# A change to a kernel

A Trainium2 kernel in raw Bass. Each change is traced through the code before it is run; then its result is given, and at the end why.

## The inputs

From the reference program:

~~~python
D_MODEL = 1024
BATCH = 1
SEQ = 512
DEPTH = 2
CHUNK = 128
RET_HEADS = 4
RET_QK_DIM = 128
RET_V_DIM = 256
RET_QK_WIDTH = RET_HEADS * RET_QK_DIM
RET_V_WIDTH = RET_HEADS * RET_V_DIM
GMLP_GROUPS = 4
GMLP_WIDTH = D_MODEL
GMLP_GROUP_DIM = GMLP_WIDTH // GMLP_GROUPS
POOL_WINDOWS = (2, 4, 8, 16)
POOL_GROUPS = 4
POOL_WIDTH = D_MODEL
POOL_GROUP_DIM = POOL_WIDTH // POOL_GROUPS
N_BRANCH = 3
BRANCH_WIDTH = D_MODEL
D_FF = 4 * D_MODEL
N_MOD = 6
ROPE_BASE = 10000.0
EPS = 1e-6
SPLITS = (RET_QK_WIDTH, RET_QK_WIDTH, RET_V_WIDTH, RET_V_WIDTH,
          GMLP_WIDTH, GMLP_WIDTH, POOL_WIDTH, N_BRANCH * D_MODEL)
D_IN = 2 * RET_QK_WIDTH + 2 * RET_V_WIDTH + 2 * GMLP_WIDTH + POOL_WIDTH + N_BRANCH * D_MODEL
N_A_LAYERS = DEPTH // 2
N_B_LAYERS = DEPTH - N_A_LAYERS
A_HEADS = 16
A_HEAD_DIM = D_MODEL // A_HEADS
A_QKV_WIDTH = 3 * A_HEADS * A_HEAD_DIM
Q_BLOCK = 128
B_GROUPS = ((128, 1), (512, 4), (2048, 16))
B_N_GROUPS = len(B_GROUPS)
B_HEADS_PER_GROUP = 8
def setup_inputs(seed=0):
    out = dict(first_inputs(seed))
    for name, value in second_inputs(seed + 1).items():
        if name != "x":
            out[name + "_2"] = value
    return out
def setup_inputs(seed=0):
    import zlib
    import numpy as np
    out = dict(_drawn_inputs(seed))
    spreads = {}
    factors = {'norm1': 4.821,
     'norm2': 3.449,
     'bs_gmlp': 2.72,
     'vnorm_gmlp': 8.0,
     'b_pool': 29.19,
     'kv_norm_g_2': 3.232,
     'ffn_conv_b_2': 2.869}
    for name, (base, spread) in spreads.items():
        noise = np.random.default_rng([zlib.crc32(name.encode()), seed]).standard_normal(out[name].shape)
        drawn = base * np.exp(spread * noise) if base else spread * noise
        out[name] = __import__('jax').numpy.asarray(drawn.astype(out[name].dtype))
    for name, factor in factors.items():
        out[name] = (out[name] * factor).astype(out[name].dtype)
    return out
~~~

## The kernel

This version passes the check below. Parts that the changes do not touch are left out, as marked.

~~~python
from contextlib import ExitStack, contextmanager
import numpy as np
import concourse.bass as bass
from concourse import mybir
F32 = mybir.dt.float32
F32R = mybir.dt.float32r
I32 = mybir.dt.int32
ACT = mybir.ActivationFunctionType
ALU = mybir.AluOpType
AX = mybir.AxisListType
P = 128
S = 512
D = 1024
KT = D // P
TT = S // P
LAYERS = 2
# ... lines 17 to 19 left out
SLABS = (8, 8, 6)
# ... lines 21 to 25 left out
TILE = KT * P
# ... lines 27 to 35 left out
FFN2_TILES = 2 * sum(SLABS) + 8 * len(SLABS)
TILES = LAYERS * LAYER_TILES + (16 + 8 + 8 + FFN2_TILES) + (12 + 12 + 12 + 4 + FFN2_TILES)
C_ID, C_ONES, C_FOLD, C_CAUSAL, C_EDGE = 0, P, 2 * P, 3 * P, 4 * P
# ... lines 39 to 50 left out
    def next(self, k=1):
        self.n += k
        return self.value()
def span(i, n):
    return slice(i, i + n) if isinstance(i, int) else bass.ds(i, n)
def at(i):
    return slice(i, i + 1) if isinstance(i, int) else bass.ds(i, 1)
# ... lines 58 to 68 left out
def build(nc, stream, first, xT, cvec, pos, consts, decay, tables, vec1, ws, bs, vec2, wf, outT):
    with ExitStack() as ctx:
        def sb(name, shape, dt=F32):
            return ctx.enter_context(nc.sbuf_tensor(name, shape, dt))
        def sem(name):
            return ctx.enter_context(nc.semaphore(name))
        raw = sb("raw", [P, RING, TILE])
        hi = sb("hi", [P, RING, TILE], F32R)
        lo = sb("lo", [P, RING, TILE], F32R)
        x = sb("x", [P, KT, S])
        with nc.sbuf_tensor("hH", [P, KT, S], F32R) as hH, nc.sbuf_tensor("hL", [P, KT, S], F32R) as hL:
            pass
        hF = sb("hF", [P, 2 * KT * S])
        with nc.sbuf_tensor("yH", [P, KT, S], F32R) as yH, nc.sbuf_tensor("yL", [P, KT, S], F32R) as yL:
            pass
        yF = sb("yF", [P, 2 * KT * S])
        with nc.sbuf_tensor("halved", [P, 3 * KT, S], F32R) as halved:
            pass
        act3 = sb("act3", [P, 3 * KT, S])
        halfB, halfA, halfM = halved[:, KT:2 * KT], halved[:, 0:KT], halved[:, 2 * KT:3 * KT]
        A, B, M = act3[:, 0:KT], act3[:, KT:2 * KT], act3[:, 2 * KT:3 * KT]
        st = sb("st", [P, 4, S])
        with nc.sbuf_tensor("tabR", [P, 4, S], F32R) as tabR:
            pass
        tab = sb("tab", [P, 3072])
        with nc.sbuf_tensor("scrR", [P, 1280], F32R) as scrR:
            pass
        scr = sb("scr", [P, 1280])
        cst = sb("cst", [P, C_ALL])
        v1 = sb("v1", [P, LAYERS * V_ALL])
# ... lines 99 to 108 left out
        pb = ctx.enter_context(nc.psum_tensor("pb", [P, 8, S], F32))
# ... lines 110 to 112 left out
        wsT = scr[:, 0:512].rearrange("p (g t) -> p g t", g=4)
        bsb = scr[:, 512:1024].rearrange("p (g t) -> p g t", g=4)
        ident, fold = cst[:, C_ID:C_ID + P], cst[:, C_FOLD:C_FOLD + 16]
        zT = tab[:, 0:S]
        rows = tab[:, S:2 * S]
# ... lines 118 to 127 left out
        sqH = lambda h: yL[:, h % 2]
        sqL = lambda h: yL[:, 2 + h % 2]
        sumH, sumL, root_sq = halved[:, 4], halved[:, 5], act3[:, 7]
# ... lines 131 to 133 left out
        lower, upper = slice(0, 64), slice(64, P)
        KaL = halved[:, 2 * KT:3 * KT]
# ... lines 136 to 160 left out
        row_cols = lambda it: slice(P, 3 * P) if it == 1 else slice(0, (it + 1) * P)
        A_BLOCKS = [(j, hp) for j in range(TT) for hp in range(2)]
# ... lines 163 to 176 left out
        def bias_B(hp, half):
            if hp and not half:
                return scr[:, 2 * S:2 * S + 256]
# ... lines 180 to 186 left out
        def out_B(p):
            at = 8 + 2 * (p % 2)
            return yF[:, at * S:(at + 1) * S], yF[:, (at + 1) * S:(at + 2) * S]
        OUTS = [(0, n, 2) for n in range(0, KT, 2)] + [(1, n, 2) for n in range(0, KT - 2, 2)] + [(1, KT - 2, 1), (1, KT - 1, 1)]
        HALF = (slice(0, S // 2), slice(S // 2, S))
# ... lines 192 to 197 stand in the diff
                return yF[:, n * TILE:(n + 1) * TILE]
            return act3[:, KT + 2 * (n - 8):KT + 2 * (n - 8) + 2].rearrange("p a s -> p (a s)")
        wfHL = scrR[:, 2 * S:2 * S + KT * 32].rearrange("p (k n) -> p k n", k=KT)
        midH, midL = halved[:, KT:2 * KT], halved[:, 2 * KT:3 * KT]
        gain2 = sb("gain2", [P, 8])
# ... lines 203 to 212 left out
        tile_done = sem("tile_done")
        half_full = sem("half_full")
        token_full = sem("token_full")
        bank_free = sem("bank_free")
        st_free = sem("st_free")
        setup_in = sem("setup_in")
        pos_in = sem("pos_in")
        vec_in = sem("vec_in")
        tab_in = sem("tab_in")
# ... lines 222 to 227 stand in the diff
        fold_in = sem("fold_in")
        vec1_in = sem("vec1_in")
        half_squares = sem("half_squares")
        mod_ready = sem("mod_ready")
        xr_ready = sem("xr_ready")
# ... lines 233 to 257 left out
        y_ready = sem("y_ready")
# ... lines 259 to 307 left out
        r_copied = sem("r_copied")
# ... lines 309 to 327 left out
        def _(sp):
# ... lines 329 to 336 left out
            sp.dma_start(scr[:, 0:S].bitcast(I32), pos).then_inc(pos_in, 16)
# ... lines 338 to 367 left out
        def _(pool):
            pool.dma_start(v1[:], vec1).then_inc(vec1_in, 16)
            pool.dma_start(v2[:], vec2).then_inc(vec_in, 16)
            banks, layers, vecs, sq, osq, osr, lr = Count(4), Count(), Count(), Count(), Count(), Count(), Count()
# ... lines 372 to 410 left out
            for k in range(POOL_RESTS):
                if k < RING:
                    pool.wait_ge(hi_ready, k + 1)
                    pool.tensor_tensor(lo[:, k], raw[:, k], hi[:, k].bitcast(F32), ALU.subtract)
# ... lines 415 to 418 left out
            for l in range(LAYERS):
                pool.wait_ge(layer_done, layers.next())
                pool.dma_start(scr[:, 0:512], ws[span(l, 1)].rearrange("a p c -> (a p) c")).then_inc(ws_in, 16)
                pool.dma_start(scr[:, 512:1024], bs[span(l, 1)].to_broadcast([P, 512])).then_inc(ws_in, 16)
# ... lines 423 to 434 left out
                banks.next(16)
                sum_squares()
                if l < LAYERS - 1:
# ... lines 438 to 440 left out
                banks.next(LAYER_BANKS - 16)
            pool.wait_ge(layer_done, 1 + LAYERS)
# ... lines 443 to 451 left out
            pool.wait_ge(y_ready, 56 * LAYERS + 8)
            pool.dma_start(dist, tables[:, 0:2 * S]).then_inc(dist_in, 16)
            sum_all(split=True)
            sum_all()
            banks.next(24 + 8 + FFN2_TILES)
            pool.wait_ge(bank_free, banks.next(12))
# ... lines 458 to 463 stand in the diff
                if p:
                    pool.wait_ge(b_row_max, 4 * p)
                for hp in range(2):
                    for g, (half, at) in enumerate(((0, 0), (1, 0), (1, P))):
                        w = 256 if g == 0 else P
# ... lines 469 to 473 left out
            banks.next(12)
# ... lines 475 to 477 left out
        def _(pe):
            tiles, banks = Count(4), Count()
# ... lines 480 to 485 left out
            def three(out, whi, wlo, ahi, alo, first, last):
                pe.matmul(out, whi, ahi, start=first, stop=False)
                pe.matmul(out, whi, alo, start=False, stop=False)
                return pe.matmul(out, wlo, ahi, start=False, stop=last)
            def tile_T(s, aH, aL, ks=KT, ready=None, ada=False, between={}):
                pe.wait_ge(lo_ready, tiles.next(5 if ada and s == 3 else 1))
                pe.wait_ge(bank_free, banks.next())
                for k in range(ks):
# ... lines 494 to 497 left out
                    w = slice(k * P, (k + 1) * P)
                    ins = three(pb[:, s], hi[:, s, w], lo[:, s, w], aH[:, k], aL[:, k], k == 0, k == ks - 1)
                ins.then_inc(tile_done, 1)
            def first_T(aH, aL, ready, ks=KT, between={}):
                for k in range(ks):
                    if k in between:
                        between[k]()
                    w = slice(k * P, (k + 1) * P)
# ... lines 506 to 509 left out
                    for s in range(3):
                        if k == 0:
                            pe.wait_ge(lo_ready, tiles.next())
                            pe.wait_ge(bank_free, banks.next())
                        pe.matmul(pb[:, s], hi[:, s, w], aH[:, k], start=k == 0, stop=False)
                        pe.matmul(pb[:, s], lo[:, s, w], aH[:, k], start=False, stop=False)
# ... lines 516 to 523 left out
            def tiles_T(n, aH, aL, ready, ks=KT, peel=False, ada=False, between={}):
# ... lines 525 to 528 left out
                with repeat(pe, n // RING, {tiles: RING + 4 * ada, banks: RING}):
                    for s in range(RING):
                        tile_T(s, aH, aL, ks, ready if s == 0 else None, ada)
            def spread_c():
                for k in range(KT):
                    ins = pe.matmul(pb[:, 6 + k // 4, k % 4 * P:(k % 4 + 1) * P], cs[:, 1, k:k + 1].to_broadcast([P, P]),
                                    ident, start=True, stop=True)
# ... lines 536 to 542 left out
            def tiles_N(groups, aH, aL, ada=False):
                with repeat(pe, groups, {tiles: RING + 4 * ada, banks: RING}):
                    for s in range(RING):
                        pe.wait_ge(lo_ready, tiles.next(5 if ada and s == 3 else 1))
                        for t in range(TT):
                            if s == 0:
                                pe.wait_ge(bank_free, banks.next())
                            for kk in range(2):
                                k = 2 * s + kk
                                w, a = slice(kk * S, (kk + 1) * S), slice(t * P, (t + 1) * P)
                                pe.matmul(pb[:, t], aH[:, k, a], hi[:, s, w], start=k == 0, stop=False)
                                pe.matmul(pb[:, t], aL[:, k, a], hi[:, s, w], start=False, stop=False)
                                ins = pe.matmul(pb[:, t], aH[:, k, a], lo[:, s, w], start=False, stop=k == KT - 1)
                            if s == RING - 1 and t < TT - 1:
                                ins.then_inc(token_full, 1)
                        ins.then_inc(tile_done, 1)
            def keep_busy(n, bank=7):
                for _ in range(n):
                    pe.matmul(pb[:, bank, 0:P], ident, ones, start=True, stop=True)
            def column_sums(k, first, last):
                for t in range(TT):
                    ins = pe.matmul(pb[:, 4, t:t + 1], A[:, k, t * P:(t + 1) * P], ones[:, 0:1],
                                    start=first and t == 0, stop=last and t == TT - 1)
# ... lines 566 to 573 left out
            def spread_rows():
                pe.wait_ge(rs_ready, rs.next())
                for t in range(TT):
                    ins = pe.matmul(pb[:, 5, t * P:(t + 1) * P], stat[:, 8 + t:9 + t].to_broadcast([P, P]), ident,
# ... lines 578 to 592 left out
            def first_tiles():
# ... lines 594 to 601 left out
                pe.wait_ge(bank_free, banks.next(RING))
# ... lines 603 to 608 left out
                on(0, lo, hH, (0,))
# ... lines 610 to 612 left out
                on(1, lo, hH, (0,))
# ... lines 614 to 620 left out
                on(0, lo, hH, (1,))
                on(1, lo, hH, (1,))
# ... lines 623 to 625 left out
                on(2, lo, hH, two)
# ... lines 627 to 634 left out
                for k in range(3):
                    on(k, lo, hH, (2,))
                rounded_in(3)
                on(3, hi, hH, four_of)
                on(3, lo, hH, three_of)
# ... lines 640 to 643 left out
                on(4, lo, hH, three_of)
                pe.wait_ge(lo_ready, tiles.next())
                for k in range(5):
                    on(k, lo, hH, (3,))
# ... lines 648 to 650 left out
                for k in range(5, KT - 1):
                    rounded_in(k)
                    on(k, hi, hH, four_of)
                    on(k, lo, hH, four_of)
# ... lines 655 to 658 left out
                for s in two:
                    on(k, hi, hH, (s,))
                    on(k, lo, hH, (s,))
                pe.wait_ge(h_ready, 1)
                for s in four_of:
                    if s >= 2:
                        on(k, hi, hH, (s,))
                        on(k, lo, hH, (s,))
                    pe.matmul(pb[:, s], hi[:, s, k * P:], hL[:, k], start=False, stop=True).then_inc(tile_done, 1)
            def second_tiles():
                pe.wait_ge(hi_ready, RING + 1)
                for k in range(KT):
                    w = slice(k * P, (k + 1) * P)
                    pe.matmul(pb[:, RING], hi[:, 0, w], hH[:, k], start=k == 0, stop=False)
                    pe.matmul(pb[:, RING], hi[:, 0, w], hL[:, k], start=False, stop=False)
                for s in range(RING):
                    pe.wait_ge(lo_ready, tiles.next())
                    for k in range(KT):
                        w = slice(k * P, (k + 1) * P)
                        if s == 0:
                            ins = pe.matmul(pb[:, RING], lo[:, s, w], hH[:, k], start=False, stop=k == KT - 1)
                        else:
                            ins = three(pb[:, RING + s], hi[:, s, w], lo[:, s, w], hH[:, k], hL[:, k],
                                        k == 0, k == KT - 1)
                    ins.then_inc(tile_done, 1)
            def upper_tiles(aH, aL):
                for s in range(RING):
                    pe.wait_ge(lo_ready, tiles.next())
                    for k in range(KT):
                        w = slice(k * P, (k + 1) * P)
                        ins = three(pb[:, RING + s], hi[:, s, w], lo[:, s, w], aH[:, k], aL[:, k], k == 0, k == KT - 1)
# ... lines 690 to 712 left out
            def last_tiles_halved(aH, aL):
                for s in (2, 3):
                    pe.wait_ge(lo_ready, tiles.next())
                    pe.wait_ge(bank_free, banks.next())
# ... lines 717 to 728 left out
            def final_tiles(aH, aL, ks):
                for s in (1, 2, 3):
                    pe.wait_ge(lo_ready, tiles.next())
                    pe.wait_ge(bank_free, banks.next())
                    half_tile(s, s, aH, aL, HALF[0], ks=ks).then_inc(half_full, 1)
                pe.wait_ge(bank_free, banks.value(-1))
# ... lines 735 to 737 left out
            def first_tiles_halved(h0):
                for half, c in enumerate(HALF):
                    for k in range(KT):
# ... lines 741 to 746 left out
                        for s in range(3):
                            if half == k == 0:
                                pe.wait_ge(lo_ready, tiles.next())
                                pe.wait_ge(bank_free, banks.next())
# ... lines 751 to 796 left out
            for l in range(LAYERS):
# ... lines 798 to 835 left out
                banks.next(RING)
# ... lines 837 to 839 left out
                pe.wait_ge(bank_free, banks.value(-4))
# ... lines 841 to 865 left out
                def mix_tile(n):
                    pe.wait_ge(mix_free, mix.next())
                    for t in range(TT):
# ... lines 869 to 880 left out
                for g in range(4):
                    pe.wait_ge(lo_ready, tiles.next())
                    pe.wait_ge(bank_free, banks.next(2))
                    pe.wait_ge(half_ready, half_k.next(2))
                    for e in range(2):
                        for k in range(2):
                            w = slice(k * 256 + e * P, k * 256 + (e + 1) * P)
                            ins = three(pb[:, (2 * g + e) % 4], hi[:, g, w], lo[:, g, w],
# ... lines 889 to 902 left out
                with repeat(pe, 3, {tiles: 16, banks: 16, y_k: 8}):
                    tiles_T(8, yH, yL, (y_ready, y_k.value()))
                    y_k.next(8)
                    tiles_T(8, hH, hL, None)
                if l < LAYERS - 1:
                    for n in range(6):
                        tile_T(n % RING, yH, yL, ready=None if n else (y_ready, y_k.value()))
                    last_tiles_halved(yH, yL)
                else:
                    tiles_T(8, yH, yL, (y_ready, y_k.value()))
                y_k.next(8)
            def conv_ffn(mean_at, last=False):
                h0 = h_k.value()
                h_k.next(8)
                for j, n in enumerate(SLABS):
                    if j == 0:
                        tiles_T(2 * n, yH, yL, (h_ready, h0), peel=True, between={mean_at: late_mean})
                    else:
                        tiles_T(2 * n, yH, yL, None)
                    if last and j == len(SLABS) - 1:
                        first_T(midH, midL, (y_ready, y_k.value()), n)
                        tile_T(0, midH, midL, n)
                        final_tiles(midH, midL, n)
                    else:
                        tiles_T(8, midH, midL, (y_ready, y_k.value()), ks=n, peel=True)
# ... lines 928 to 940 left out
            for t in range(TT):
# ... lines 942 to 947 left out
            for t in range(TT):
# ... lines 949 to 952 left out
            def row_unit(u):
                p, its = u // 3, ROW_UNITS[u % 3]
                for it in its:
                    w = (it + 1) * P
                    for hp in range(2):
                        n = 2 * u + hp
                        a = slice(hp * 64, hp * 64 + 64)
                        if n >= 4 and it == its[0]:
                            pe.wait_ge(row_max, n - 3)
                        pe.matmul(pb[:, 4 + n % 4, row_cols(it)], halved[a, p, it * P:(it + 1) * P], halved[a, 8 + p, 0:w],
                                  start=True, stop=False)
                    for hp in range(2):
                        n = 2 * u + hp
                        a = slice(hp * 64, hp * 64 + 64)
# ... lines 967 to 971 left out
            def row_maxima():
                pe.wait_ge(row_max, 2 * N_ROW_UNITS)
                for it in range(TT):
                    ins = pe.matmul(pb[0:16, 7, it * P:(it + 1) * P], mcol[:, it * 16:(it + 1) * 16], ident,
                                    start=True, stop=True)
                ins.then_inc(max_full, 1)
            for g in range(2):
                for s in range(RING):
                    pe.wait_ge(lo_ready, tiles.next())
                    for t in range(TT):
                        if s == 0:
                            pe.wait_ge(bank_free, banks.next())
                        for kk in range(2):
                            k = 2 * s + kk
                            w, a = slice(kk * S, (kk + 1) * S), slice(t * P, (t + 1) * P)
                            pe.matmul(pb[:, t], hH[:, k, a], hi[:, s, w], start=k == 0, stop=False)
                            pe.matmul(pb[:, t], hL[:, k, a], hi[:, s, w], start=False, stop=False)
                            ins = pe.matmul(pb[:, t], hH[:, k, a], lo[:, s, w], start=False, stop=k == KT - 1)
                        if t == TT - 1:
# ... lines 991 to 993 left out
                        if g == s == t == 0:
                            pe.wait_ge(c_neg, 1)
                            for b in range(TT):
                                ins = pe.matmul(pb[0:16, 5, b * P:(b + 1) * P], negc[:, b * 16:(b + 1) * 16], ident,
# ... lines 998 to 1008 left out
            def scores_A(p):
                halfs = [slice(q * 64, q * 64 + 64) for q in range(2)]
                def outs(j):
                    return [pb[:, a_bank(p, q, j), a_col(j):a_col(j) + S - j * P] for q in range(2)]
                def products(j):
                    ks = slice(j * P, (j + 1) * P)
                    for e, (kt, qt) in enumerate(((halved[:, 8 + p], halved[:, p]), (halved[:, 8 + p], yH[:, p]),
                                                  (KaL[:, p], halved[:, p]))):
# ... lines 1017 to 1023 left out
                for j in range(TT):
# ... lines 1025 to 1028 left out
                    elif j < 2:
                        pe.wait_ge(bank_free, banks.value(-1 - j))
# ... lines 1031 to 1035 left out
            def values_A(p):
# ... lines 1037 to 1042 left out
                for n, (j, hp) in enumerate(A_BLOCKS):
                    pe.wait_ge(sT_masked, 8 * p + n + 1)
                    ins = pe.matmul(pb[:, pv_bank(p, hp), j * P:S], block_A(p, j)[:, hp * 64:hp * 64 + P], probsA(p, hp, j),
                                    start=j == 0, stop=j == TT - 1)
                    if j == TT - 1:
# ... lines 1048 to 1051 left out
                    scores_A(p + 1)
                values_A(p)
            y_base = [y_k.value()]
            tiles_T(8, hH, hL, (y_ready, y_base[0]), peel=True)
            y_k.next(8)
            conv_ffn(4)
# ... lines 1058 to 1066 stand in the diff
            pair_of = (slice(0, 64), slice(64, 128))
            def row_item(p, c):
                i, qs = 4 * p + c, slice(c * P, (c + 1) * P)
                if c == 0:
                    pe.wait_ge(b_hi, p + 1)
                if i >= 2:
                    pe.wait_ge(b_row_max, i - 1)
                ks = slice((c - 1) * P, (c + 1) * P) if c else qs
                o = slice(0 if c else P, 256)
# ... lines 1076 to 1082 left out
            def max_rows():
                pe.wait_ge(b_row_max, 16)
                for half in range(2):
                    for c in range(TT):
                        m = 32 * half + 8 * c
                        ins = pe.matmul(pb[0:8, 6 + half, c * P:(c + 1) * P], mcol[:, m:m + 8], ident,
                                        start=True, stop=True)
                ins.then_inc(b_max_full, 1)
            def scores_B(U):
# ... lines 1092 to 1094 left out
                if U in (1, 2):
                    pe.wait_ge(bank_free, banks.value(-2 * U))
# ... lines 1097 to 1110 left out
            def values_B(U):
# ... lines 1112 to 1117 left out
                for hp in range(2):
                    out = pb[:, 4 + 2 * (p % 2) + hp]
                    pe.wait_ge(bT_exp, 2 * U + hp + 1)
                    for j in range(b_width(u) // P):
                        o = by_residue(out)[:, j] if u >= 2 else out[:, (j + u) * P:(j + u + 1) * P]
                        ins = pe.matmul(o, block_B(p, g, j)[:, hp * 64:hp * 64 + P], probs_B(u, hp)[:, j * P:(j + 1) * P],
# ... lines 1124 to 1140 stand in the diff
                            ins.then_inc(token_full, 1)
                        slot = 16 * g + 4 * s + t
                        if slot in B_ITEMS_AT:
                            p, c = B_ITEMS_AT[slot]
                            row_item(p, c)
                            row_item(p, c + 1)
                        if slot == B_MAX_AT:
                            max_rows()
                        if slot == B_FIRST_AT:
                            scores_B(0)
            for U in range(1, B_UNITS + 2):
                if U < B_UNITS:
                    scores_B(U)
                if U >= 2:
# ... lines 1155 to 1161 stand in the diff
                pe.wait_ge(bank_free, banks.next(2))
                for e in range(2):
                    for k in range(3):
                        slice_B(s, e, k)
            pe.wait_ge(y_ready, y_k.value() + 4)
            y_k.next(4)
# ... lines 1168 to 1176 stand in the diff
                ins.then_inc(tile_done, 1)
            conv_ffn(5, last=True)
            final_mean(1)
            assert tiles.n == TILES + 4, (tiles.n, TILES)
        @block.scalar
        def _(act):
# ... lines 1183 to 1187 left out
            def tick(s, static=None, ada=False):
# ... lines 1189 to 1196 left out
                act.activation(hi[:, s], raw[:, s], ACT.Copy).then_inc(hi_ready, 1)
# ... lines 1198 to 1226 left out
            def token_wait(t):
                if t < TT - 1:
# ... lines 1229 to 1231 left out
            def tiles_N(groups, drain, ada=False):
                def body(i):
                    for s in range(2 * RING if ada else RING):
                        tick(s, ada=ada and s < RING)
                    for t in range(TT):
# ... lines 1237 to 1246 left out
            def to_x_halved(shift, peel=False):
# ... lines 1248 to 1255 left out
                for n in range(KT - 1):
                    if n or not peel:
                        tick(n % RING)
                    if n:
                        square_of(n - 1, slice(0, S))
# ... lines 1261 to 1278 left out
            def to_late(dst, gain, double=False, second=None):
                def work(k):
                    act.wait_ge(x_added, xa.next())
                    act.activation(dst[:, k], x[:, k], ACT.Identity, bias=0.0, scale=gain[:, k:k + 1]).then_inc(h_rounded, 1)
# ... lines 1283 to 1285 left out
                    if second is not None:
                        act.activation(yH[:, k], x[:, k], ACT.Identity, bias=0.0, scale=second[:, k:k + 1]
# ... lines 1288 to 1290 left out
            def wide_rows():
                tick(0)
                act.wait_ge(late_added, la.next())
                act.activation(sumH, A[:, 0], ACT.Copy).then_inc(late_rounded, 1)
                act.wait_ge(summed, sums.next())
                act.activation(rows, pb[:, 5], ACT.Abs_reciprocal_sqrt, bias=epsc, scale=-2.0)
                act.drain()
                act.activation(root_sq, rows, ACT.Square).then_inc(rooted, 1)
# ... lines 1299 to 1306 left out
            spreads = Count(4 * LAYERS - 1)
            def late_rows(double=False):
# ... lines 1309 to 1314 left out
                act.activation(rows, pb[:, 5], ACT.Copy).then_inc(r_copied, 1)
# ... lines 1316 to 1333 left out
            def first_hi(s):
                split.next()
                act.wait_ge(landed[s], land[s].next(16))
                act.activation(hi[:, s], raw[:, s], ACT.Copy).then_inc(hi_ready, 1)
# ... lines 1338 to 1356 left out
                def drain(i, s):
                    to_st(s, func=ACT.Identity if s % 2 else ACT.Sigmoid)
                tiles_T(16, drain, ada=ada)
            of, means, oa = Count(1), Count(), Count()
            for l in range(LAYERS):
                def drain_to(first, func):
                    def drain(i, s):
                        act.activation(act3[:, at(i * RING + s + first), :], pb[:, s:s + 1], func
                                       ).then_inc(bank_free, 1)
                    return drain
                def drain_tok(first, func):
                    def drain(i, t):
                        act.activation(act3[:, bass.ds(i + first + 2 * t, 1), :], pb[:, t:t + 1], func
                                       ).then_inc(bank_free, 1)
                    return drain
                tiles_T(8, lambda i, s: None, uses_st=False, peel=True)
                tiles_N(2, drain_tok(8, ACT.Copy))
                def head_out(h):
                    for e in range(2):
                        o = pb[:, 2 + 2 * (h % 2) + e]
                        act.wait_ge(o_full, of.next())
                        act.activation(A[:, h + 4 * e], o, ACT.Copy)
# ... lines 1379 to 1387 left out
                def rounded_sum(h):
                    act.wait_ge(osq_added, oa.next())
                    act.activation(sqH(h), Osq[h % 2][:, 0:S], ACT.Copy).then_inc(osq_rounded, 1)
# ... lines 1391 to 1409 left out
                for n in range(KT):
# ... lines 1411 to 1413 left out
                    act.wait_ge(y_ready, l * 56 + (8 + n + 1))
                    act.activation(A[:, n], pb[:, s], ACT.Copy).then_inc(bank_free, 1)
# ... lines 1416 to 1429 left out
                if l < LAYERS - 1:
# ... lines 1431 to 1435 left out
            def conv_ffn(layer):
                wide_rows()
                first = 0
                for j, n in enumerate(SLABS):
# ... lines 1440 to 1445 left out
                    for i in range(2 * n):
# ... lines 1447 to 1457 left out
                        if i % 2 == 0 and m:
                            act.wait_ge(product, pr.next())
                            act.activation(midH[:, m - 1], A[:, 2 * (m - 1) % RING], ACT.Copy).then_inc(product_hi, 1)
                    gate(n - 1)
                    first += n
                    if j < len(SLABS) - 1:
# ... lines 1464 to 1466 left out
            def split_hi(first):
                for n in range(8):
# ... lines 1469 to 1473 left out
                    act.activation(halved[:, first + n], st[:, s], ACT.Copy).then_inc(qk_hi, 1)
            split_hi(0)
            act.wait_ge(f_full, 1)
            act.activation(zT[0:32], pb[0:32, 4], ACT.Copy).then_inc(zT_ready, 1)
# ... lines 1478 to 1485 left out
            for g in range(2):
                for s in range(RING):
                    tick(s)
                if g:
                    act.wait_ge(max_full, 1)
                    for a in (0, 64):
                        act.activation(mRow[a:a + 16], pb[0:16, 7], ACT.Copy, scale=-1.0).then_inc(max_row, 1)
                    done.next(RING)
                for t in range(2 if g else TT):
# ... lines 1495 to 1498 left out
                    src = pb[:, t].rearrange("p (q a e) -> p q a e", q=4, a=2)
                    r = r_tok[:, t:t + 1]
                    if g == 0:
                        act.activation(values_into(0, 4, t), src, ACT.Identity, bias=0.0, scale=r)
                    else:
                        act.activation(values_into(4, 3, t), src[:, 0:3], ACT.Identity, bias=0.0, scale=r)
                        act.activation(values_into(7, 1, t), src[:, 3:4], ACT.Identity, bias=0.0, scale=r)
# ... lines 1506 to 1514 left out
            def values_out_A(p):
                o, l = out_A(p)
                act.wait_ge(pv_full, 2 * (p + 1))
                if p >= 2:
                    act.wait_ge(y_ready, y_seen + p - 1)
                for hp in range(2):
                    a = slice(hp * 64, hp * 64 + 64)
                    b = slice(64 - hp * 64, P - hp * 64)
                    act.activation(l[a], pb[b, pv_bank(p, hp)], ACT.Copy).then_inc(pv_out, 1)
                    act.activation(o[a], pb[a, pv_bank(p, hp)], ACT.Copy).then_inc(pv_out, 1)
            y_seen = 56 * LAYERS
            exps_A(0)
            for p in range(A_HEADS // 2):
                if p + 1 < A_HEADS // 2:
                    exps_A(p + 1)
                values_out_A(p)
            late_tiles(to_late(yH, v2[:, W_FFN:W_FFN + 8]), ACT.Abs_reciprocal_sqrt)
# ... lines 1532 to 1537 stand in the diff
                for a in (0, 64):
                    act.activation(cRow[a:a + 8], pb[0:8, 6], ACT.Copy, scale=-1.0).then_inc(b_max_row, 1)
                    act.activation(mRow[a:a + 8].rearrange("p (r b) -> p r b", r=4), by_residue(pb[0:8, 6]), ACT.Copy,
                                   scale=-1.0).then_inc(b_max_row, 1)
            def operands(p):
                act.drain()
# ... lines 1544 to 1547 left out
                for n in range(6):
                    act.activation(hi_B(n), act3[:, 12 * (n // 3) + 4 * (n % 3) + p], ACT.Copy)
                act.drain().then_inc(b_hi, 1)
            for g in range(3):
# ... lines 1552 to 1558 left out
                for t in range(TT):
                    token_wait(t)
                    src = pb[:, t].rearrange("p (q a e) -> p q a e", q=4, a=2)
                    r = (r_resid if g else r_tok)[:, t:t + 1]
                    act.activation(values_into_B(0, 3, g, t), src[:, 0:3], ACT.Identity, bias=0.0, scale=r)
                    act.activation(values_into_B(3, 1, g, t), src[:, 3:4], ACT.Identity, bias=0.0, scale=r)
# ... lines 1565 to 1572 left out
            def values_out_B(p):
                o, l = out_B(p)
                if p >= 2:
                    act.wait_ge(y_ready, y_seen + 8 + sum(SLABS) + 8 + p - 1)
                for hp in range(2):
                    a, b = slice(hp * 64, hp * 64 + 64), slice(64 - hp * 64, P - hp * 64)
                    act.wait_ge(b_pv_full, 8 * p + 7 + hp)
                    act.activation(l[a], pb[b, 4 + 2 * (p % 2) + hp], ACT.Copy).then_inc(b_pv_out, 1)
                    act.activation(o[a], pb[a, 4 + 2 * (p % 2) + hp], ACT.Copy).then_inc(b_pv_out, 1)
# ... lines 1582 to 1587 left out
            work = to_late(yH, v2[:, W_FFN + 8:W_FFN + 16])
# ... lines 1589 to 1606 left out
            for n in range(KT - 3):
                tick(n % RING, TILES - KT + n)
                if n:
                    final_square(n - 1, slice(0, S))
            final_square(KT - 4, slice(0, S))
# ... lines 1612 to 1616 left out
        def _(dve):
# ... lines 1618 to 1633 left out
            def tick(s, static=None, ada=None, width=TILE):
# ... lines 1635 to 1643 left out
                dve.tensor_tensor(lo[:, s, 0:width], raw[:, s, 0:width], hi[:, s, 0:width].bitcast(F32), ALU.subtract
# ... lines 1645 to 1692 left out
            def halves(src, dH, dL, by=1):
                dve.tensor_copy(dH, src)
                dve.drain()
                dve.tensor_tensor(dL, src, dH.bitcast(F32), ALU.subtract)
                dve.drain().then_inc(y_ready, by)
# ... lines 1698 to 1736 left out
            def kv_rest(k):
                g = W_KV + k
                dve.wait_ge(kv_rounded, kvs.next())
                dve.scalar_tensor_tensor(yL[:, k], x[:, k], v2[:, g:g + 1], yH[:, k].bitcast(F32), ALU.mult,
                                         ALU.subtract).then_inc(y_ready, 1)
# ... lines 1742 to 1760 left out
            def add_halved(gate, gain, shift, peel=False):
# ... lines 1762 to 1777 left out
                for n in range(KT - 2):
# ... lines 1779 to 1781 left out
                    add(n, n % RING, slice(0, S)).then_inc(bank_free, 1)
# ... lines 1783 to 1951 left out
            for l in range(LAYERS):
# ... lines 1953 to 2051 left out
                def pool_tile(n):
                    g, src, cur = n // 2, A[:, n], A[:, n]
                    turns = [scr[:, 0:S], scr[:, S:2 * S]]
                    for j in range(g + 1):
                        d, dst = 2 ** j, turns[j % 2]
# ... lines 2057 to 2062 left out
                    dst = turns[(g + 1) % 2]
# ... lines 2064 to 2122 left out
            def conv_ffn(layer):
# ... lines 2124 to 2126 left out
                dve.scalar_tensor_tensor(rows, root_sq, 1.5, rows, ALU.add, ALU.mult)
                dve.drain()
                first = 0
                for j, n in enumerate(SLABS):
# ... lines 2131 to 2136 left out
                    for i in range(2 * n):
# ... lines 2138 to 2140 left out
                        dve.tensor_tensor(st[:, s], pb[:, s], rows, ALU.mult).then_inc(bank_free, 1)
# ... lines 2142 to 2147 left out
                        if i % 2 and m:
# ... lines 2149 to 2151 left out
                            dve.drain().then_inc(y_ready, 1)
# ... lines 2153 to 2166 left out
                    if j < len(SLABS) - 1:
# ... lines 2168 to 2190 left out
            def tiles_split(scale, hi_at, dst):
                def rest(n):
                    dve.wait_ge(qk_hi, hs.next())
                    dve.tensor_tensor(dst[:, n], st[:, n % RING], halved[:, hi_at + n].bitcast(F32), ALU.subtract)
                for n in range(8):
# ... lines 2196 to 2200 left out
                    dve.scalar_tensor_tensor(st[:, s], pb[:, s], scale, rows, ALU.mult, ALU.mult).then_inc(bank_free, 1)
# ... lines 2202 to 2208 left out
            dve.wait_ge(r_copied, rc.next())
            tiles_split(0.125, 0, yH)
            dve.wait_ge(z_full, 1)
            for t in range(TT):
# ... lines 2213 to 2246 left out
            for t in (2, 3):
# ... lines 2248 to 2251 left out
                src = pb[:, t].rearrange("p (q a e) -> p q a e", q=4, a=2)
                for first, q in ((4, slice(0, 3)), (7, slice(3, 4))):
                    dve.tensor_scalar(values_into(first, q.stop - q.start, t), src[:, q], r_tok[:, t:t + 1], None, ALU.mult)
# ... lines 2255 to 2269 left out
            late_tiles(lambda k: late_rest(k, yH, yL, v2[:, W_FFN:W_FFN + 8]))
# ... lines 2271 to 2274 left out
            dve.wait_ge(r_copied, rc.next())
            for n in range(24):
# ... lines 2277 to 2281 left out
                if n % 12 < 4:
                    dve.scalar_tensor_tensor(act3[:, n], pb[:, s], scale, rows, ALU.mult, ALU.mult).then_inc(bank_free, 1)
                else:
                    dve.scalar_tensor_tensor(act3[:, n].rearrange("p (r b) -> p r b", r=4), by_residue(pb[:, s]), scale,
                                             by_residue(rows), ALU.mult, ALU.mult).then_inc(bank_free, 1)
# ... lines 2287 to 2291 left out
            def max_item(p, c):
# ... lines 2293 to 2295 left out
                for hp in range(2):
                    for half in range(2):
                        o = slice(0 if c else P, 256) if half == 0 else slice(256, 512)
# ... lines 2299 to 2302 left out
            def max_rows():
                dve.wait_ge(b_max_full, 1)
                m = scr[0:8, 0:S]
# ... lines 2306 to 2318 left out
            def output(p, part):
                o, l = out_B(p)
                if part < 2:
                    dve.wait_ge(b_pv_out, 4 * (p + 1))
                    a = slice(part * 256, part * 256 + 256)
                    dve.reciprocal(l[:, a], l[:, a])
                    dve.drain()
                else:
                    dve.tensor_tensor(l, o, l, ALU.mult)
                    dve.drain()
                    halves(l, yBH[:, p], yBL[:, p])
            for g in range(3):
                for s in range(RING):
                    tick(s)
                    for t in range(TT):
# ... lines 2334 to 2347 left out
            output(B_PAIRS - 2, 2)
            for part in range(3):
                output(B_PAIRS - 1, part)
            dve.wait_ge(bank_free, drained.value())
            tick(0)
            for s in range(RING):
# ... lines 2354 to 2360 stand in the diff
                for n in ((), (0, 1), (), range(2, KT))[s]:
                    late_rest(n, yH, yL, v2[:, W_FFN + 8:W_FFN + 16])
            tick(0)
            conv_ffn(1)
            def last_add(n, bank, c):
                ins = dve.tensor_tensor(x[:, n, c], pb[:, bank, c], x[:, n, c], ALU.add)
# ... lines 2367 to 2380 left out
            for n in range(KT - 3):
                tick(n % RING, TILES - KT + n)
                dve.wait_ge(tile_done, done.next())
                last_add(n, n % RING, slice(0, S)).then_inc(bank_free, 1)
# ... lines 2385 to 2440 left out
def kernel(**inputs):
# ... lines 2442 to 2446 left out
    for l in range(LAYERS):
# ... lines 2448 to 2452 left out
        own, late = ada[l], ada[(l + 1) % LAYERS]
# ... lines 2454 to 2460 left out
    def conv_ffn(l):
        up, down, at = tiles_t(a["ffn_w_up_2"][l]), a["ffn_w_down_2"][l], 0
        for n in SLABS:
# ... lines 2464 to 2476 left out
    vec1 = np.concatenate([columns(a[n][l]) for l in range(LAYERS) for n in (
# ... lines 2478 to 2482 left out
    data = {
# ... lines 2484 to 2488 left out
        "ws": np.ascontiguousarray(a["ws_gmlp"].transpose(0, 3, 1, 2).reshape(LAYERS, P, 512)),
        "bs": a["bs_gmlp"].reshape(LAYERS, 512),
# ... lines 2491 to 2499 left out
~~~

## The check

Each version is built for the chip and then run in the instruction-level simulator with its race detector on. The run must end, and the outputs must be finite and agree with the reference within bounds. A version can fail by a data race, a semaphore race, a deadlock, NaN or inf, wrong values, a read of memory that it has not written, or a refusal by the build. The simulator fills memory that was never written with NaN and refuses most reads of bytes that still belong to an earlier tile. The race detector takes semaphore waits and drains, with what follows from them, as order. Queue order serves between TensorE's matmuls and transposes, except in the row-tile case below; on another engine it does not order a compute instruction's write after an earlier compute instruction's read, whatever the distance. It also counts as data races, when nothing orders them, two engines on one PSUM bank and 32-partition quadrant, reads included; two matmuls from different row tiles of one tiling mode into one bank and quadrant; and two Pool instructions in which different Q7 cores both read or both write the same 16 partitions, the cores being counted from each operand's start partition. A wait on an engine's compute instruction covers its earlier compute instructions. Most reads of SBUF or PSUM bytes last written under another tensor's name are refused, padding included.

## Change 1, to the kernel above

~~~diff
--- before.py
+++ after.py
@@ -192,6 +192,7 @@
         B_PAIRS, B_UNITS = 4, 16
         yBH, yBL = halved[:, 12:16], halved[:, 16:20]
         by_residue = lambda a: a.rearrange("p (b r) -> p r b", r=4)
+        yrH, yrL = halved[:, 0:KT], halved[:, KT:2 * KT]
         c_all = pb[:, 6:8]
         def first_at(n):
             if n < 8:
@@ -222,6 +223,8 @@
         ws_ready = sem("ws_ready")
         layer_done = sem("layer_done")
         c_act = sem("c_act")
+        y_turned = sem("y_turned")
+        r_turned = sem("r_turned")
         c_in = sem("c_in")
         x_in = [sem(f"x_in{n}") for n in range(4)]
         freq_in = sem("freq_in")
@@ -458,6 +461,11 @@
             for area, n in ((hF, 42), (stF, 6)):
                 pool.memset(area[:, 0:n * 192].rearrange("p (b e) -> p b e", e=192)[:, :, 64:128], 1.0)
             pool.drain().then_inc(b_ones, 1)
+            pool.wait_ge(y_ready, 56 * LAYERS + 8 + sum(SLABS) + 8)
+            for k in range(KT):
+                for src, dst in ((yH, yrH), (yL, yrL)):
+                    pool.tensor_copy(dst[:, k].rearrange("p (r b) -> p r b", r=4), by_residue(src[:, k]))
+            pool.drain().then_inc(y_turned, 1)
             pool.wait_ge(dist_in, 16)
             pool.wait_ge(bank_free, banks.next(12))
             for p in range(B_PAIRS):
@@ -1058,9 +1066,9 @@
             h0 = h_k.value()
             h_k.next(8)
             tiles_T(12, hH, hL, (h_ready, h0), peel=True, between={4: late_sums, 7: late_spread})
-            pe.wait_ge(r_copied, 2)
+            pe.wait_ge(r_turned, 1)
             for t in range(TT):
-                ins = pe.matmul(pb[:, 4, t:t + 1], rows[:, t:S:4], ident[:, 0:1], start=t == 0, stop=t == TT - 1)
+                ins = pe.matmul(pb[:, 4, t:t + 1], scr[:, S + t * P:S + (t + 1) * P], ident[:, 0:1], start=t == 0, stop=t == TT - 1)
             ins.then_inc(resid_full, 1)
             tiles_T(12, yH, yL, (y_ready, y_k.value()))
             y_k.next(8)
@@ -1124,17 +1132,20 @@
                                         start=u == j == 0, stop=u == j == 3)
                     ins.then_inc(b_pv_full, 1)
             for g in range(3):
+                if g == 1:
+                    pe.wait_ge(y_turned, 1)
                 for s in range(RING):
                     pe.wait_ge(lo_ready, tiles.next())
                     for t in range(TT):
                         if s == 0:
                             pe.wait_ge(bank_free, banks.next())
-                        a = slice(t, S, 4) if g else slice(t * P, (t + 1) * P)
+                        a = slice(t * P, (t + 1) * P)
+                        vH, vL = (yrH, yrL) if g else (yH, yL)
                         for kk in range(2):
                             k, w = 2 * s + kk, slice(kk * S, (kk + 1) * S)
-                            pe.matmul(pb[:, t], yH[:, k, a], hi[:, s, w], start=k == 0, stop=False)
-                            pe.matmul(pb[:, t], yL[:, k, a], hi[:, s, w], start=False, stop=False)
-                            ins = pe.matmul(pb[:, t], yH[:, k, a], lo[:, s, w], start=False, stop=k == KT - 1)
+                            pe.matmul(pb[:, t], vH[:, k, a], hi[:, s, w], start=k == 0, stop=False)
+                            pe.matmul(pb[:, t], vL[:, k, a], hi[:, s, w], start=False, stop=False)
+                            ins = pe.matmul(pb[:, t], vH[:, k, a], lo[:, s, w], start=False, stop=k == KT - 1)
                         if t == TT - 1:
                             ins.then_inc(tile_done, 1)
                         elif s == RING - 1:
@@ -1155,7 +1166,7 @@
                     values_B(U - 2)
             def slice_B(s, e, k):
                 w = slice((4 * e + k) * P, (4 * e + k + 1) * P)
-                return three(pb[:, (2 * s + e) % 4], hi[:, s, w], lo[:, s, w], yBH[:, k], yBL[:, k], k == 0, k == 3)
+                return three(pb[:, 2 * s + e], hi[:, s, w], lo[:, s, w], yBH[:, k], yBL[:, k], k == 0, k == 3)
             pe.wait_ge(y_ready, y_k.value() + 3)
             for s in range(2):
                 pe.wait_ge(lo_ready, tiles.next())
@@ -1168,9 +1179,9 @@
             for s in range(2):
                 slice_B(s, 0, 3)
                 slice_B(s, 1, 3).then_inc(tile_done, 1)
+            banks.next(4)
             for s in range(2, RING):
                 pe.wait_ge(lo_ready, tiles.next())
-                pe.wait_ge(bank_free, banks.next(2))
                 for e in range(2):
                     for k in range(4):
                         ins = slice_B(s, e, k)
@@ -1532,6 +1543,8 @@
             conv_ffn(0)
             late_tiles(to_late(hH, v2[:, W_MIX + 8:W_MIX + 16], second=v2[:, W_KV:W_KV + 8]))
             late_rows()
+            act.activation(scr[:, S:2 * S].rearrange("p (r b) -> p r b", r=4), by_residue(pb[:, 5]), ACT.Copy
+                           ).then_inc(r_turned, 1)
             tiles_T(24, lambda i, s: None, uses_st=False, peel=True)
             def max_rows():
                 act.wait_ge(b_max, 1)
@@ -2354,7 +2367,7 @@
                 dve.wait_ge(tile_done, done.next())
                 for n in (2 * s, 2 * s + 1):
                     drained.next()
-                    dve.tensor_tensor(x[:, n], pb[:, n % 4], x[:, n], ALU.add).then_inc(bank_free, 1)
+                    dve.tensor_tensor(x[:, n], pb[:, n], x[:, n], ALU.add).then_inc(bank_free, 1)
                     dve.drain().then_inc(x_added, 1)
                 if s + 1 < RING:
                     tick(s + 1)
~~~

### Trace

1. The diff, hunk by hunk.
 - `yrH, yrL = halved[:, 0:KT], halved[:, KT:2 * KT]`: new names for `halved` columns 0-7 and 8-15.
 - New semaphores `y_turned` and `r_turned`.
 - Pool: after the ones memset, a wait for `y_ready`, 16 `tensor_copy` from `yH`/`yL` into `yrH`/`yrL`, and a drain that raises `y_turned`.
 - PE: waits `r_turned` 1 instead of `r_copied` 2, and takes its stationary from `scr[:, S + t*P : ...]` instead of `rows[:, t:S:4]`.
 - PE value tiles: g = 1 waits `y_turned`; g = 1, 2 read `yrH`/`yrL` contiguously.
 - PE output projection: bank `2 * s + e` (0-7) instead of modulo 4; two `bank_free` waits become `banks.next(4)`.
 - ACT: copies bank 5, turned, into `scr[:, S:2S]` and raises `r_turned`.
 - DVE: adds from `pb[:, n]` instead of `pb[:, n % 4]`.

2. Which bytes are `yrH` and `yrL`? `halved` is opened as `[P, 3 * KT, S]` F32R and closed with `pass`; then `act3 = sb("act3", [P, 3 * KT, S])` takes the same size at once. Further evidence is that `midH` is `halved[:, KT:2 * KT]`, and that `A`, `B`, `M` and `halfA`, `halfB`, `halfM` pair two names over one area. Column c of `halved` is column c of `act3`. So the Pool writes `act3` columns 0 to 15, 2048 bytes per column per partition.

3. What lives in `act3` in that phase? DVE drains the 24 query and key tiles with `for n in range(24):` and `dve.scalar_tensor_tensor(act3[:, n], pb[:, s], scale, rows, ...)`, or the rearranged form for `n % 12 >= 4`. Trip n = 0 writes column 0, n = 12 writes column 12, n = 23 writes column 23. All 24 columns are used. A reader is ACT's `operands(p)`: `act.activation(hi_B(n), act3[:, 12 * (n // 3) + 4 * (n % 3) + p], ACT.Copy)`. For p = 0 it reads columns 0, 4, 8, 12, 16, 20; for p = 3 it reads 3, 7, 11, 15, 19, 23. Columns 0-15 therefore stay live at least until the operands of the last pair are made, during or after the value phase.

4. When does the Pool write? Its preceding wait is `pool.wait_ge(bank_free, banks.next(12))`, before the memsets of `hF`, which covers the first 12 drains (columns 0-11). Then it needs `y_ready` at 56 * 2 + 8 + 22 + 8 = 150. The 22 are the FFN products and the last 8 are `kv_rest(0..7)`, each raising `y_ready` by 1. The next wait on `bank_free`, `pool.wait_ge(bank_free, banks.next(12))`, which covers drains 12-23, stands after the copies and the `y_turned` drain. So nothing on the Pool orders the copies after DVE's drains of n = 12..15.

5. Could DVE's drains n = 12..15 be ordered after the Pool instead? DVE waits on tile completion from PE there. PE's key tiles are `tiles_T(12, yH, yL, (y_ready, y_k.value()))`, which wait on `y_ready`, not on `y_turned`. The first PE wait on `y_turned` is at g = 1 of the value loop, after all 24 query and key tiles have been issued and four value tiles besides. No drained lines need the Pool's copies. The reverse direction fails too: reaching 150 needs only `kv_rest`, whose results the key tiles consume, so it precedes the drain of n = 12.

6. Run the copies. k = 0 writes columns 0 and 8; k = 4 writes columns 4 and 12; k = 7 writes 7 and 15. DVE writes columns 12, 13, 14, 15 from the first four key tiles. Column 12 is written by Pool trip k = 4 (`yrL[:, 4]`) and by DVE trip n = 12, with neither step 4 nor step 5 giving an order. That is a write-write race on SBUF between two engines.

7. Is the damage confined to that? No. Columns 0-11 were written by DVE with queries scaled by `rows`; the Pool replaces them, ordered after the drains. `operands(0)` on ACT then reads columns 0, 4, 8 as `act3` while the bytes were last written as `halved`, which the simulator refuses, and the values would be wrong queries anyway. That read needs all query and key drains for its pair, including n = 20, so it follows the conflict of step 6.

8. Row turn: ACT's `by_residue(pb[:, 5])` puts row position 4b + r at r * 128 + b. PE formerly took `rows[:, t:S:4]`, position 4b + t; now columns S + t*128 + b hold the same values. `r_turned` 1 follows the `scr` write on ACT, so the new PE read has its writer, under the name `scr`. The two operands are both fp32. Where `dist` lies is in left-out lines, so its overlap with `scr` is not decided here.

9. Value matmuls: `yrH[:, k, t*P:(t+1)*P]` after the turn has residue t in order, equal to the old `slice(t, S, 4)`. The g = 1 wait on `y_turned` 1 is met by the drain, which waits for the engine's copies. The indexing is sound; only the storage is not.

10. Projection banks: `2 * s + e` gives 0, 1 / 2, 3 / 4, 5 / 6, 7. Banks 4-7 last held `values_B` outputs, read by ACT in `values_out_B`. PE passes `pe.wait_ge(y_ready, y_k.value() + 4)` first, and DVE's `output(p, part)` raises that after `b_pv_out` at 4 * (p + 1), so ACT's reads are finished. DVE reads `pb[:, n]` with n = 2s, 2s + 1, the same banks, after `tile_done`. `banks.next(4)` keeps the old total of 2 + 2. This place closes.

11. Forecast. The new Pool copies share `act3` columns 12-15 with DVE's key-tile drains, unordered on every schedule. That conflict is met ahead of the refused or wrong read by `operands`, which comes later. A data race on SBUF is the expected first failure.

Verdict before the run: it fails with a data race (chance of passing: 3 in 100).

### Result

The version failed with a data race.

~~~text
RaceCondition: Single-core race (core 0)
WRITE(act3) without proper synchronization with prior op WRITE(halved) which is Pool instruction #172, but this WRITE is only synchronized with Pool instructions through #160.
Prior Instruction I-563 :  PL TensorCopy out=[dt.float32r@halved_set+6144:[[12288, 128], [1, 512]]] in=[dt.float32r@yL_set+2048:[[4096, 128], [1, 4], [4, 128]]] 
Current Instruction I-19735 : DVE TensorScalarPtr wait:S[tile_done]>=461 out=[dt.float32@act3_set+6144:[[12288, 128], [1, 512]]] in=[dt.float32@pb_set:[[4096, 128], [1, 512]], 1, dt.float32@tab_set+512:[[3072, 128], [1, 512]]] op0=AluOpType.mult reverse0=False op1=AluOpType.mult reverse1=False apply_transpose=False is_tensor_scalar_addr=False is_scalar_tensor_tensor=True is_tensor_tensor_scan=False negate_second_output=False  update:S[bank_free]++1
~~~

## Trying a fix

Step 6 found it: offset 6144 is column 12, so I-563 is the copy `yrL[:, 4]` from `yL` column 4, and I-19735 is the drain n = 12. Step 3 shows both targets live; a repair that keeps the turn must turn `yH` and `yL` outside `act3`, after their last natural-order read.

~~~diff
--- before.py
+++ after.py
@@ -193,5 +193,5 @@
         yBH, yBL = halved[:, 12:16], halved[:, 16:20]
         by_residue = lambda a: a.rearrange("p (b r) -> p r b", r=4)
-        yrH, yrL = halved[:, 0:KT], halved[:, KT:2 * KT]
+        yrH, yrL = yH, yL
         c_all = pb[:, 6:8]
         def first_at(n):
@@ -462,9 +462,4 @@
                 pool.memset(area[:, 0:n * 192].rearrange("p (b e) -> p b e", e=192)[:, :, 64:128], 1.0)
             pool.drain().then_inc(b_ones, 1)
-            pool.wait_ge(y_ready, 56 * LAYERS + 8 + sum(SLABS) + 8)
-            for k in range(KT):
-                for src, dst in ((yH, yrH), (yL, yrL)):
-                    pool.tensor_copy(dst[:, k].rearrange("p (r b) -> p r b", r=4), by_residue(src[:, k]))
-            pool.drain().then_inc(y_turned, 1)
             pool.wait_ge(dist_in, 16)
             pool.wait_ge(bank_free, banks.next(12))
@@ -1576,4 +1571,15 @@
                     act.activation(values_into_B(0, 3, g, t), src[:, 0:3], ACT.Identity, bias=0.0, scale=r)
                     act.activation(values_into_B(3, 1, g, t), src[:, 3:4], ACT.Identity, bias=0.0, scale=r)
+                    if g == 0 and t == TT - 1:
+                        for v in (yH, yL):
+                            for k in range(0, KT, TT):
+                                act.drain()
+                                for b in range(TT):
+                                    act.activation(pb[:, b].rearrange("p (r b) -> p r b", r=4),
+                                                   by_residue(v[:, k + b].bitcast(F32)), ACT.Copy)
+                                act.drain()
+                                for b in range(TT):
+                                    act.activation(v[:, k + b], pb[:, b], ACT.Copy)
+                        act.drain().then_inc(y_turned, 1)
                     act.drain().then_inc(bank_free, 1)
             def exps_B(U):
~~~

ACT turns the columns in place through banks 0-3 once the last g = 0 tile is done, so every natural-order read has ended; PE's wait on `y_turned` keeps g = 1 off those banks and columns. Drains separate each read from its overwrite, and `act3` is untouched. No new wait of ACT can close a cycle. Left-out uses of banks 4-7 beside the widened projection remain the main risk. Chance of passing: 72 in 100.

The patched version passed the check.

The run confirms the in-place turn for the check: no race, and right values. It was not run on a chip. The patch cures the fault: turned stationary reads stay, and `act3` is left alone. It gives up the Pool's turning beside the key tiles; ACT now turns between g = 0 and g = 1, with PE held at `y_turned`. That ACT has waited for the last g = 0 tile cannot be read from the printed lines, since `token_wait`'s last branch is left out; the race detector found no overwrite ahead of PE's reads, which bears it out. The try's "after their last natural-order read" binds only a turn in place: a turn into other free bytes could come earlier.

## Why change 1 failed

The rule is the check's: two engines' writes to the same bytes need an order between them, made by semaphore waits and drains with what follows from them, whatever names the bytes carry. Before the change these lines were safe because, as far as the printed lines show, DVE alone wrote those columns in this phase, and PE read `yH` and `yL` in place with a stride.

A chip could be harmed (not run): the Trainium skill, in "Trainium Architecture — The Big Picture", says that the engines run in parallel and synchronize only through semaphores. Besides, columns 0 to 11 hold values that `operands` still reads, so copies ordered after the drains but ahead of those reads would destroy them too.

The trace in hindsight. The forecast was right. Steps 2 to 6 decided it, and they hold: the pair they name is the one in the message. Step 7's second fault, the overwritten live columns, is absent from the patched version, whose copies no longer write `act3`; no run shows it alone. Step 8 left the place of `dist` open because of left-out lines; the patched version keeps `r_turned`, the `scr` copy and step 10's eight banks, and it passed, so both stand for the check. Step 9 was right that only the storage was at fault: the patched version keeps PE's matmul lines of the change and moves the turned columns onto `yH` and `yL` themselves.

To carry over. When a change stages a new copy in an existing buffer, list every name over those bytes and every writer and reader of them until the copy's last use, then check that each conflicting pair of accesses is ordered, by waits and drains with what follows from them, in the direction that the values need.
